# A change to a kernel

A Trainium2 kernel in Tile. Each change is traced through the code before it is run; then its result is given, and at the end why.

## The inputs

From the reference program:

~~~python
D_MODEL = 1024
BATCH = 1
SEQ = 512
DEPTH = 2
N_HEADS_ATTN = 8
HEAD_DIM = 64
ATTN_WIDTH = N_HEADS_ATTN * HEAD_DIM
ROPE_DIM = HEAD_DIM // 4
ROPE_THETA = 500000.0
IDX_HEADS = 8
IDX_DIM = 64
IDX_ROPE_DIM = IDX_DIM // 4
INDEX_TOPK = 256
Q_BLOCK = 64
LRU_WIDTH = 512
LRU_BLOCKS = 8
LRU_BLOCK_DIM = LRU_WIDTH // LRU_BLOCKS
CONV_WIDTH = 4
LRU_C = 8.0
GMLP_WIDTH = 512
GMLP_GROUPS = 8
GMLP_GROUP_DIM = GMLP_WIDTH // GMLP_GROUPS
CHUNK = 128
N_BRANCH = 3
BRANCH_WIDTH = 512
FFN_DIM = 4 * D_MODEL
PLE_DIM = 256
EPS = 1e-6
IN_SPLITS = (ATTN_WIDTH, ATTN_WIDTH, ATTN_WIDTH, IDX_HEADS * IDX_DIM, IDX_DIM, IDX_HEADS,
             LRU_WIDTH, LRU_WIDTH, GMLP_WIDTH, GMLP_WIDTH, N_BRANCH * D_MODEL)
IN_WIDTH = sum(IN_SPLITS)
kernel_name = 'hybrid_dsa_rglru_gmlp_block'
_drawn_inputs = setup_inputs
def setup_inputs(seed: int = 0) -> dict:
    key = jax.random.key(seed)
    ks = jax.random.split(key, 32)
    f32 = jnp.float32
    def nrm(k, shape, fan_in):
        return jax.random.normal(k, shape, f32) * (fan_in ** -0.5)
    def gain(k, n):
        return 1.0 + 0.05 * jax.random.normal(k, (DEPTH, n), f32)
    u = jax.random.uniform(ks[10], (DEPTH, LRU_WIDTH), f32, 0.9, 0.999)
    base = u ** (1.0 / LRU_C)
    lru_lambda = jnp.log(base) - jnp.log1p(-base)
    return {
        'x': jax.random.normal(ks[0], (BATCH, SEQ, D_MODEL), f32),
        'p': jax.random.normal(ks[1], (DEPTH, BATCH, SEQ, PLE_DIM), f32),
        'positions': jnp.broadcast_to(jnp.arange(SEQ, dtype=jnp.int32), (BATCH, SEQ)),
        'g_pre_mix': gain(ks[2], D_MODEL),
        'w_in': nrm(ks[3], (DEPTH, D_MODEL, IN_WIDTH), D_MODEL),
        'conv_w': nrm(ks[4], (DEPTH, CONV_WIDTH, LRU_WIDTH), CONV_WIDTH),
        'conv_b': 0.01 * jax.random.normal(ks[5], (DEPTH, LRU_WIDTH), f32),
        'w_rg_a': nrm(ks[6], (DEPTH, LRU_BLOCKS, LRU_BLOCK_DIM, LRU_BLOCK_DIM), LRU_BLOCK_DIM),
        'b_rg_a': 0.01 * jax.random.normal(ks[7], (DEPTH, LRU_WIDTH), f32),
        'w_rg_x': nrm(ks[8], (DEPTH, LRU_BLOCKS, LRU_BLOCK_DIM, LRU_BLOCK_DIM), LRU_BLOCK_DIM),
        'b_rg_x': 0.01 * jax.random.normal(ks[9], (DEPTH, LRU_WIDTH), f32),
        'lru_lambda': lru_lambda,
        'g_gmlp_v': gain(ks[11], GMLP_WIDTH),
        'w_spatial': nrm(ks[12], (DEPTH, GMLP_GROUPS, CHUNK, CHUNK), CHUNK),
        'b_spatial': 1.0 + 0.1 * jax.random.normal(ks[13], (DEPTH, GMLP_GROUPS, CHUNK), f32),
        'w_branch': nrm(ks[14], (DEPTH, N_BRANCH, BRANCH_WIDTH, D_MODEL), BRANCH_WIDTH),
        'w_out': nrm(ks[15], (DEPTH, D_MODEL, D_MODEL), D_MODEL),
        'g_post_mix': gain(ks[16], D_MODEL),
        'g_pre_ffn': gain(ks[17], D_MODEL),
        'w_ffn_up': nrm(ks[18], (DEPTH, D_MODEL, FFN_DIM), D_MODEL),
        'w_ffn_down': nrm(ks[19], (DEPTH, FFN_DIM, D_MODEL), FFN_DIM),
        'g_post_ffn': gain(ks[20], D_MODEL),
        'w_ple': nrm(ks[21], (DEPTH, PLE_DIM, D_MODEL), PLE_DIM),
        'w_ple_gate': nrm(ks[22], (DEPTH, D_MODEL, D_MODEL), D_MODEL),
        'g_post_ple': gain(ks[23], D_MODEL),
    }
def setup_inputs(seed=0):
    import zlib
    import numpy as np
    out = dict(_drawn_inputs(seed))
    spreads = {}
    factors = {'b_rg_a': 64.0, 'b_rg_x': 47.956, 'g_gmlp_v': 2.892, 'conv_b': 2.887}
    for name, (base, spread) in spreads.items():
        noise = np.random.default_rng([zlib.crc32(name.encode()), seed]).standard_normal(out[name].shape)
        drawn = base * np.exp(spread * noise) if base else spread * noise
        out[name] = __import__('jax').numpy.asarray(drawn.astype(out[name].dtype))
    for name, factor in factors.items():
        out[name] = (out[name] * factor).astype(out[name].dtype)
    return out
~~~

## The kernel

This version passes the check below. Parts that the changes do not touch are left out, as marked.

~~~python
from contextlib import contextmanager
import concourse.bass as bass
import concourse.tile as tile
from concourse import mybir
from concourse._compat import with_exitstack
from concourse.masks import make_identity
F32 = mybir.dt.float32
F32R = mybir.dt.float32r
BF16 = mybir.dt.bfloat16
I32 = mybir.dt.int32
AF = mybir.ActivationFunctionType
ALU = mybir.AluOpType
PSUM = bass.MemoryType.PSUM
DEPTH = 2
S = 512
D = 1024
KT = 8
TOPK = 128
EPS = 1e-6
NEG = -1.0e30
IDX_SCALE = (64 ** -0.5) * (8 ** -0.5)
ATT_SCALE = 64 ** -0.5
TILES = (
# ... lines 24 to 34 left out
TILE_AT = {n: i for i, n in enumerate(TILES)}
V_PRE, V_POST, V_FFN, V_PFFN, V_PPLE = 0, 8, 16, 24, 32
V_CW, V_CB, V_BA, V_BX, V_LAM, V_GV = 40, 56, 60, 64, 68, 72
NVEC = 76
def f32v(ap):
    return ap.bitcast(F32)
@with_exitstack
def hybrid_block_kernel(ctx, tc, xT, pT, pos, vec, bsp, freq, w_in, w_lru, w_sp, w_br, w_out, w_up, w_dn, w_ple, w_gate, out, depth=DEPTH, dbg=None):
    nc = tc.nc
    V, A, G, PE = nc.vector, nc.scalar, nc.gpsimd, nc.tensor
    cp = ctx.enter_context(tc.tile_pool(name="cp", bufs=1))
    wp = ctx.enter_context(tc.tile_pool(name="wp", bufs=1))
    tp = ctx.enter_context(tc.tile_pool(name="tp", bufs=1))
    pp = ctx.enter_context(tc.tile_pool(name="pp", bufs=1, space=PSUM))
    uid = [0]
    def nm(p):
        uid[0] += 1
        return f"{p}_{uid[0]}"
    def tmp(dt=F32):
        return tp.tile([128, S], dt, tag="tmp", name=nm("tmp"), bufs=NTMP)
    def small(n, tag="sm", bufs=8):
        return cp.tile([128, n], F32, tag=tag, name=nm(tag), bufs=bufs)
    def ps_mm():
        return pp.tile([128, 512], F32, tag="mm", name=nm("mm"), bufs=NMM)
    def ps_at():
        return pp.tile([128, 512], F32, tag="at", name=nm("at"), bufs=8 - NMM)
    def slot(tag, dt=F32, big=False):
        return cp.tile([128, 4, S] if big else [128, S], dt, tag=tag, name=nm(tag))
    NTMP = 11
    NMM = 4
    NWB = 4
    X = [cp.tile([128, S], F32, tag=f"X{k}", name=f"X{k}") for k in range(KT)]
    ident = cp.tile([128, 128], F32, tag="ident", name="ident")
    make_identity(nc, ident)
    ones2 = cp.tile([128, 2], F32, tag="ones2", name="ones2")
    V.memset(ones2, 1.0)
    mhalf = cp.tile([128, 4], F32, tag="mhalf", name="mhalf")
    V.memset(mhalf, -0.5)
    BIAS = [cp.tile([128, 128 * (t + 1)], BF16, tag=f"bias{t}", name=f"bias{t}") for t in range(4)]
    tri = BIAS[0]
    G.memset(tri, 0.0)
    G.affine_select(out=tri, in_=tri, compare_op=ALU.is_ge, fill=NEG, base=0, pattern=[[-1, 128]], channel_multiplier=1)
    fq = cp.tile([128, 8], F32, tag="fq", name="fq")
    posi = cp.tile([128, 4], I32, tag="posi", name="posi")
    ropeC = cp.tile([128, S], F32, tag="ropeC", name="ropeC")
    ropeS = cp.tile([128, S], F32, tag="ropeS", name="ropeS")
    def rope_tables():
        pf = small(4)
        V.tensor_copy(pf, posi)
        ang = small(32, "ang", 5)
        a3 = ang.rearrange("p (t f) -> p t f", t=4)
        V.tensor_tensor(a3, pf[:, :, None].to_broadcast([128, 4, 8]), fq[:, None, :].to_broadcast([128, 4, 8]), op=ALU.mult)
        two_pi = 6.283185307179586
        c1 = 6.28125
        c2 = 0.0019340515136718750
        c3 = two_pi - c1 - c2
        magic = 12582912.0
        for dst, quarter in ((ropeC, 0.25), (ropeS, 0.0)):
            n = small(32, "ang", 5)
            V.tensor_scalar(n, ang, 1.0 / two_pi, quarter, op0=ALU.mult, op1=ALU.add)
            V.tensor_scalar(n, n, magic, magic, op0=ALU.add, op1=ALU.subtract)
            r = small(32, "ang", 5)
            V.scalar_tensor_tensor(r, n, -c1, ang, op0=ALU.mult, op1=ALU.add)
            V.scalar_tensor_tensor(r, n, -c2, r, op0=ALU.mult, op1=ALU.add)
            V.scalar_tensor_tensor(r, n, -c3, r, op0=ALU.mult, op1=ALU.add)
            V.tensor_scalar(r, r, two_pi * quarter, 3.1415925, op0=ALU.add, op1=ALU.min)
            V.tensor_scalar(r, r, -3.1415925, None, op0=ALU.max)
            A.activation(r, r, AF.Sin)
            r3 = r.rearrange("p (t f) -> p t f", t=4)
            tok = tmp()
            t4 = tok.rearrange("p (t h c) -> p t h c", t=4, h=2)
            V.memset(tok, 1.0 if quarter else 0.0)
            for h in range(2):
                V.tensor_scalar(t4[:, :, h, 0:8], r3, 1.0 if quarter else -1.0, None, op0=ALU.mult)
                V.tensor_copy(t4[:, :, h, 8:16], r3)
            ps = ps_at()
            for t in range(4):
                PE.transpose(ps[:, t * 128:(t + 1) * 128], tok[:, t * 128:(t + 1) * 128], ident)
            A.copy(dst, ps)
    order = []
    for l in range(depth):
        def t_in(n, l=l):
            order.append((("in", l, n), w_in[l, TILE_AT[n]]))
# ... lines 118 to 141 left out
        for d in range(8):
            order.append((("out", l, d), w_out[l, d]))
        def up(hq):
            for i in range(8):
                order.append((("up", l, hq, i), w_up[l, hq * 8 + i]))
        def down(hq):
            for d in range(8):
                order.append((("dn", l, hq, d), w_dn[l, hq, d]))
# ... lines 150 to 162 left out
    LA = NWB - 1
    nprep = [0]
    nget = [0]
    def prep():
        i = nprep[0]
        nprep[0] += 1
        key, src = order[i]
        raw = wp.tile([128, 1024], F32, tag="wr", name=nm("wr"), bufs=3)
        nc.sync.dma_start(raw, src)
        if key[0] == "sp":
            r3 = raw.rearrange("p (g t) -> p g t", g=8)
            G.affine_select(out=r3, in_=r3, compare_op=ALU.is_ge, fill=0.0, base=0, pattern=[[0, 8], [1, 128]], channel_multiplier=-1)
        hi = wp.tile([128, 1024], F32R, tag="wh", name=nm("wh"), bufs=NWB)
        lo = wp.tile([128, 1024], F32R, tag="wl", name=nm("wl"), bufs=NWB)
        A.copy(hi, raw)
        V.tensor_sub(lo, raw, f32v(hi))
        prepared[key] = (hi, lo)
    def getw(key, ahead=LA):
        assert order[nget[0]][0] == key, (order[nget[0]][0], key)
        nget[0] += 1
        while nprep[0] < min(nget[0] + ahead, len(order)):
            prep()
        return prepared.pop(key)
    clk = [0.0]
    later = []
    queues = []
    def defer(us, fn):
        later.append((clk[0] + us, uid[0], fn))
        uid[0] += 1
    def run_later(force=False):
        while later:
            later.sort(key=lambda e: e[:2])
            if not force and later[0][0] > clk[0]:
                return
            later.pop(0)[2]()
    def add_task(q, gen):
        q["wait"].append(gen)
    def run_tasks():
        for q in queues:
            while len(q["act"]) < q["max"] and q["wait"]:
                q["act"].append([clk[0], q["wait"].pop(0)])
            for a in list(q["act"]):
                if a[0] <= clk[0]:
                    try:
                        a[0] = clk[0] + next(a[1])
                    except StopIteration:
                        q["act"].remove(a)
    def tick(us):
        clk[0] += us
        run_later()
        run_tasks()
    def finish(q):
        run_later(force=True)
        while q["act"] or q["wait"]:
            tick(0.3)
    def mm3(ps, wh, wl, xh, xl, start, stop):
        PE.matmul(ps, wh, xh, start=start, stop=False)
        PE.matmul(ps, wl, xh, start=False, stop=False)
        PE.matmul(ps, wh, xl, start=False, stop=stop)
    def gemm(ps, w, xs, kk, c0=0, st=None):
        h3, l3 = [v.rearrange("p (k c) -> p k c", k=kk) for v in w]
        for k in range(kk):
            if st is not None and k == kk - 2:
                st.partial()
            mm3(ps, h3[:, k, c0:c0 + 128], l3[:, k, c0:c0 + 128], xs[k][0], xs[k][1], k == 0, k == kk - 1)
            tick(0.65)
    @contextmanager
    def ordered():
        cur = nc.cur_bb
        n0 = len(cur.bb.instructions)
        yield
        last = {}
        for i in cur.bb.instructions[n0:]:
            if i.engine in last:
                tc.add_manual_dep(i, last[i.engine], mybir.DependencyInfo(mybir.DependencyClass.NoSync, mybir.DependencyReason.DATA), reason="ordered")
            last[i.engine] = i.name
    def gemm2(keys, xs, gen, st=None, at=2):
        ws = [[v.rearrange("p (k c) -> p k c", k=KT) for v in getw(key, 0)] for key in keys]
        pss = [ps_mm() for _ in keys]
        with ordered():
            for k in range(KT):
                next(gen)
                if k == at:
                    prep()
                if st is not None and k == KT - 1:
                    st.partial()
                for i in range(3):
                    for ps, (h3, l3) in zip(pss, ws):
                        PE.matmul(ps, (h3, l3, h3)[i][:, k], xs[k][i // 2], start=k == 0 and i == 0, stop=k == KT - 1 and i == 2)
        while nprep[0] < nget[0] + LA:
            prep()
        return pss
    def split(src, hi, lo, scale=None):
        if scale is None:
            A.copy(hi, src)
            V.tensor_sub(lo, src, f32v(hi))
        else:
            A.activation(hi, src, AF.Copy, scale=scale)
            V.scalar_tensor_tensor(lo, src, scale, f32v(hi), op0=ALU.mult, op1=ALU.subtract)
    class Stats:
        def __init__(self):
            self.acc = cp.tile([128, S], F32, tag="sacc", name=nm("sacc"), bufs=1)
            self.n = 0
            self.q = None
            self.ps = None
        def square(self, src):
            self.q = self.acc if self.n == 0 else tmp()
            A.activation(self.q, src, AF.Square)
        def accumulate(self):
            if 0 < self.n < KT - 1:
                G.tensor_add(self.acc, self.acc, self.q)
            self.n += 1
        def add(self, src):
            self.square(src)
            self.accumulate()
        def products(self, a, first):
            for t in range(4):
                PE.matmul(self.ps[:, 2 * t:2 * t + 2], a[:, t * 128:(t + 1) * 128], ones2, start=first and t == 0, stop=not first and t == 3)
        def partial(self):
            self.ps = ps_at()
            self.products(self.acc, True)
        def rstd_tok(self, div, tag="sm"):
            self.products(self.q, False)
            p3 = self.ps[:, 0:8].rearrange("p (t c) -> p t c", c=2)
            ms = small(4)
            V.tensor_scalar(ms, p3[:, :, 0], 1.0 / div, EPS, op0=ALU.mult, op1=ALU.add)
            r = small(4, tag, 8 if tag == "sm" else 2)
            G.tensor_tensor(r, ms, mhalf, op=ALU.pow)
            return r
        def rstd_bc(self, rt):
            ps = ps_at()
            for t in range(4):
                PE.transpose(ps[:, t * 128:(t + 1) * 128], rt[:, t:t + 1].to_broadcast([128, 128]), ident)
            return ps
    def xs_alloc():
        return [(slot(f"xh{k}", F32R), slot(f"xl{k}", F32R)) for k in range(KT)]
    def norm_row(st, div):
        rt = st.rstd_tok(div, "rt")
        r = cp.tile([128, S], F32, tag="R", name=nm("R"))
        A.copy(r, st.rstd_bc(rt))
        return rt, r
    def x_tiles(xs, g=None, st=None, post=None):
        if post is not None:
            ys, bc, gp, on_g = post
        def scaled(d):
            if post is not None and d < KT:
                V.scalar_tensor_tensor(ys[d], ys[d], gp[:, d:d + 1], bc, op0=ALU.mult, op1=ALU.mult)
        scaled(0)
        for d in range(KT):
            if post is not None:
                (G if d in on_g else V).tensor_add(X[d], X[d], ys[d])
            if st is not None and d > 0:
                st.accumulate()
            if xs is not None:
                hi, lo = xs[d]
                if g is None:
                    A.copy(hi, X[d])
                else:
                    A.activation(hi, X[d], AF.Copy, scale=g[:, d:d + 1])
                if st is not None:
                    st.square(X[d])
            scaled(d + 1)
            if xs is not None:
                if g is None:
                    V.tensor_sub(lo, X[d], f32v(hi))
                else:
                    V.scalar_tensor_tensor(lo, X[d], g[:, d:d + 1], f32v(hi), op0=ALU.mult, op1=ALU.subtract)
            yield d
        if st is not None:
            st.accumulate()
    vecs = [cp.tile([128, NVEC], F32, tag=f"vec{l}", name=f"vec{l}") for l in range(depth)]
# ... lines 334 to 342 left out
    post = None
    for l in range(depth):
        vc = vecs[l]
        def col(c):
            return vc[:, c:c + 1]
        XS = xs_alloc()
        st = Stats()
        if l == 0:
            rope_tables()
        first = gemm2([("in", l, "ki"), ("in", l, "qi0"), ("in", l, "qi1")], XS, x_tiles(XS, vc[:, V_PRE:V_PRE + 8], st, post), st=st, at=2 if l else 6)
        rt, R = norm_row(st, D)
        Cr, Sr = tmp(), tmp()
        V.tensor_mul(Cr, ropeC, R)
        G.tensor_mul(Sr, ropeS, R)
        def proj(name):
            ps = ps_mm()
            gemm(ps, getw(("in", l, name)), XS, KT)
            return ps
        SHUF = list(range(8, 16)) + list(range(0, 8)) + list(range(16, 32))
        def rope(ps, n=128):
            t1, u = tmp(), tmp()
            V.tensor_mul(t1[:n], ps[:n], Cr[:n])
            V.stream_shuffle(u[:n], ps[:n], mask=SHUF)
            G.tensor_mul(u[:n], u[:n], Sr[:n])
            G.tensor_add(t1[:n], t1[:n], u[:n])
            return t1
        def to_tokens(ps, fn):
            zz = tmp()
            A.copy(zz, ps)
            def turn():
                pt = ps_at()
                for t in range(4):
                    PE.transpose(pt[:, t * 128:(t + 1) * 128], zz[:, t * 128:(t + 1) * 128], ident)
                fn(pt.rearrange("p (t c) -> p t c", t=4))
            defer(3.5, turn)
# ... lines 378 to 380 left out
        ps = first[0]
# ... lines 382 to 388 left out
        WI = small(32, "wi", 2).rearrange("p (t h) -> p t h", t=4)
        def wi_turn():
            pw = ps_at()
            for t in range(1, 4):
                PE.transpose(pw[:, t * 128:(t + 1) * 128], wf[:, t * 128:(t + 1) * 128], ident)
            for t in range(1, 4):
                V.tensor_scalar(WI[:, t, :], pw[:, t * 128 + 64:t * 128 + 72], rt[:, t:t + 1], IDX_SCALE, op0=ALU.mult, op1=ALU.mult)
        defer(4.5, wi_turn)
        QI = []
        for j in range(4):
            ps = first[1 + j] if j < 2 else proj(f"qi{j}")
# ... lines 400 to 403 left out
        def qk_pair(qh, ql, kh, kl, qs, n):
            pr = [ps_at(), ps_at()]
            for i, (a, b) in enumerate(((qh, kh), (qh, kl), (ql, kh))):
                for s in range(2):
                    r = slice(64 * s, 64 * s + 64)
                    PE.matmul(pr[s][:, :n], a[r, qs], b[r, :n], start=i == 0, stop=i == 2)
            clk[0] += 6 * 0.216 * n / 512
            return pr
# ... lines 412 to 426 left out
        def indexer():
            sc = {t: tmp() for t in (1, 2, 3)}
            for t in (1, 2, 3):
                yield from scores(t, sc[t])
            for t in (1, 2, 3):
                yield from select(t, sc[t])
# ... lines 433 to 455 left out
        run_later(force=True)
        add_task(idxq, indexer())
        XC = []
# ... lines 459 to 477 left out
        def zv_rms():
            ss = small(4)
            for t in range(4):
                q = tmp()
                A.activation(q, gz[:, t, :], AF.Square, accum_out=ss[:, t:t + 1])
            V.tensor_scalar(ss, ss, 1.0 / 512, EPS, op0=ALU.mult, op1=ALU.add)
            rv = small(4)
            G.tensor_tensor(rv, ss, mhalf, op=ALU.pow)
            for t in range(4):
                split(gz[:, t, :], zvh[:, t, :], zvl[:, t, :], scale=rv[:, t:t + 1])
        def zv_gelu(j):
            def fn(p3):
                for t in range(4):
                    A.activation(gz[:, t, j * 128:(j + 1) * 128], p3[:, t], AF.Gelu_apprx_tanh, scale=rt[:, t:t + 1])
                if j == 3:
                    zv_rms()
            return fn
# ... lines 495 to 502 left out
        run_later(force=True)
        wsh, wsl = [w.rearrange("p (j c) -> p j c", j=4) for w in getw(("sp", l))]
        MX = []
        for j in range(4):
# ... lines 507 to 509 left out
            for hf in range(2):
                ps = ps_mm()
# ... lines 512 to 523 left out
        YC = []
# ... lines 525 to 532 left out
        A.activation(e, ay, AF.Exp, scale=-0.125)
        for _ in range(3):
            V.tensor_mul(e, e, e)
        z = small(4)
        V.tensor_scalar(z, e, 2.0, None, op0=ALU.add)
# ... lines 538 to 547 left out
        V.tensor_scalar(h, h, 2.0, None, op0=ALU.mult)
        V.tensor_scalar(y, y, 0.0, None, op0=ALU.max)
        V.tensor_add(h, h, y)
        sp8 = small(4, "sp8", 2)
        V.tensor_scalar(sp8, h, 8.0, None, op0=ALU.mult)
        nsp8 = small(4, "nsp8", 2)
        V.tensor_scalar(nsp8, h, -8.0, None, op0=ALU.mult)
        GG = []
# ... lines 556 to 564 left out
        for j in range(4):
            xc, xh, xl = XC[j]
            pr, pi = ps_mm(), ps_at()
# ... lines 568 to 575 left out
        YB = []
        AS = []
# ... lines 578 to 602 left out
        MA = [None] * 8
        def gate(n, d):
            ps = proj(f"g{n}_{d}")
            zz = tmp() if n else slot(f"B{d}")
            V.tensor_mul(zz, ps, R)
            A.activation(zz, zz, AF.Tanh, scale=0.5)
            return zz
        def branch(n, d, w, y, th):
            ps = ps_mm()
            gemm(ps, w, y, 4, c0=(d % 2) * 128)
            if n == 2:
                MA[d] = slot(f"M{d}")
                V.scalar_tensor_tensor(MA[d], th, 1.0, ps, op0=ALU.add, op1=ALU.mult)
            else:
                V.scalar_tensor_tensor(th, th, 1.0, ps, op0=ALU.add, op1=ALU.mult)
                (G if n else V).tensor_add(MA[d], MA[d], th)
        def gated(n, ys):
            for d in range(8):
                th = gate(n, d)
                if d % 2 == 0:
                    w = getw(("br", l, n, d // 2), ahead=1)
                branch(n, d, w, ys, th)
        gated(2, YC)
        finish(recq)
        KH, KL = slot("K0", F32R, True), slot("K1", F32R, True)
        VH, VL = slot("V0", F32R, True), slot("V1", F32R, True)
        Q, YA = [], [None] * 4
        def attention(j):
# ... lines 631 to 633 left out
            L = {}
            def logits(t):
                n = 128 * (t + 1)
                pr = qk_pair(qh, ql, kh, kl, slice(t * 128, (t + 1) * 128), max(n, 256))
                for s in range(2):
                    if t == 0:
                        L[-1, s] = tmp()
                    L[t, s] = L[-1, s][:, 256 * t:256 * t + n] if t < 2 else tmp()[:, :n]
                    lt = L[t, s]
                    mx = small(2, "mx", 8)
                    V.tensor_tensor_reduce(lt, pr[s][:, :n], BIAS[t], scale=-ATT_SCALE, scalar=3.0e38, op0=ALU.add, op1=ALU.min, accum_out=mx[:, 0:1])
                    A.activation(lt, lt, AF.Exp, scale=-1.0, bias=mx[:, 0:1], accum_out=mx[:, 1:2])
                    V.reciprocal(mx[:, 1:2], mx[:, 1:2])
                    A.activation(lt, lt, AF.Copy, scale=mx[:, 1:2])
            def turn(s, qp, kp):
                t0, t1, k0, k1 = 2 * qp, 2 * qp + 1, 2 * kp, 2 * kp + 1
                blocks = [(k0, t0), (k0, t1), (k1, t0), (k1, t1)]
                if k1 > t0:
                    blocks.pop(2)
                width = 128 * len(blocks)
                pt = ps_at()
                for c, (kt, t) in enumerate(blocks):
                    PE.transpose(pt[:, c * 128:(c + 1) * 128], L[t, s][:, kt * 128:(kt + 1) * 128], ident)
                clk[0] += 0.11 * len(blocks)
                ph, pl = tmp(F32R), tmp(F32R)
                split(pt[:, :width], ph[:, :width], pl[:, :width])
                return s, qp, kp, width, ph, pl
            def values(po, s, qp, kp, width, ph, pl):
                o = po[:, s * 256:(s + 1) * 256]
                k0, k1 = 2 * kp, 2 * kp + 1
                mm3p = ((k0, slice(0, 256), slice(0, 256)), (k1, slice(512 - width, 256), slice(256, width)))
                for kt, oc, pc in mm3p:
                    mm3(o[:, oc], VH[:, kt, vs], VL[:, kt, vs], ph[:, pc], pl[:, pc], kt == 0, kt == 2 * qp + 1)
                clk[0] += 0.65
            def store(po, qp):
                yh, yl = YA[j]
                for s in range(2):
                    r = slice(64 * s, 64 * s + 64)
                    qs = slice(qp * 256, (qp + 1) * 256)
                    split(po[r, s * 256:(s + 1) * 256], yh[r, qs], yl[r, qs])
# ... lines 674 to 677 left out
            po = ps_at()
# ... lines 679 to 699 left out
            po = ps_at()
# ... lines 701 to 708 left out
        def v_split(j):
            def fn(p3):
                fs = slice(j * 128, (j + 1) * 128)
                for t in range(4):
                    split(p3[:, t], VH[:, t, fs], VL[:, t, fs], scale=rt[:, t:t + 1])
                add_task(attq, attention(j))
            return fn
# ... lines 716 to 725 left out
        TH = [gate(0, d) for d in range(8)]
# ... lines 727 to 729 left out
        M = []
# ... lines 731 to 737 left out
        Y = []
        st = Stats()
        for d in range(8):
            ps = ps_mm()
            gemm(ps, getw(("out", l, d)), M, KT, st=st if d == 7 else None)
            yd = slot(f"M{d}")
            st.add(ps)
            A.copy(yd, ps)
            Y.append(yd)
        XS = xs_alloc()
        st2 = Stats()
        bc = st.rstd_bc(st.rstd_tok(D))
        post = (Y, bc, vc[:, V_POST:V_POST + 8], (1, 3, 5))
        first = gemm2([("up", l, 0, i) for i in range(3)], XS, x_tiles(XS, vc[:, V_FFN:V_FFN + 8], st2, post), st=st2)
        _, R = norm_row(st2, D)
        H = {}
        F = []
        def ffn_up(hq):
            if hq % 2 == 0:
                b = [slot(n, F32R, True) for n in ("K0", "K1", "V0", "V1")]
                H[hq] = [(b[i // 4][:, i % 4], b[2 + i // 4][:, i % 4]) for i in range(8)]
            else:
                H[hq] = [(slot(f"A{i}", F32R), slot(f"B{i}", F32R)) for i in range(8)]
            for i in range(8):
                if hq == 0 and i < 3:
                    ps = first[i]
                else:
                    ps = ps_mm()
                    gemm(ps, getw(("up", l, hq, i)), XS, KT)
                t = tmp()
                V.tensor_mul(t, ps, R)
                V.scalar_tensor_tensor(t, t, 0.0, t, op0=ALU.max, op1=ALU.mult)
                split(t, H[hq][i][0], H[hq][i][1])
        def ffn_down(hq):
            for d in range(8):
                ps = ps_mm()
                gemm(ps, getw(("dn", l, hq, d)), H[hq], KT, st=st3 if (hq, d) == (3, 7) else None)
                if hq == 0:
                    F.append(slot(f"M{d}"))
                    A.copy(F[d], ps)
                else:
                    V.tensor_add(F[d], F[d], ps)
                if hq == 3:
                    st3.add(F[d])
# ... lines 782 to 788 left out
        st3 = Stats()
# ... lines 790 to 794 left out
        r3 = st3.rstd_tok(D)
        PL = [slot("K0", F32, True), slot("K1", F32, True)]
        for c in range(2):
            w = getw(("ple", l, c), ahead=1)
            if c == 1:
                bc = st3.rstd_bc(r3)
            for i in range(4):
                ps = ps_mm()
                gemm(ps, w, [(pv[:, k], pv[:, 2 + k]) for k in range(2)], 2, c0=i * 128)
                A.copy(PL[c][:, i], ps)
        XS = xs_alloc()
        post = (F, bc, vc[:, V_PFFN:V_PFFN + 8], (1, 2, 3, 5, 6))
        first = gemm2([("gate", l, i) for i in range(3)], XS, x_tiles(XS, post=post))
        P = []
        st4 = Stats()
        for d in range(8):
            if d < 3:
                ps = first[d]
            else:
                ps = ps_mm()
                gemm(ps, getw(("gate", l, d)), XS, KT, st=st4 if d == 7 else None)
            pd = slot(f"B{d}")
            A.activation(pd, ps, AF.Tanh, scale=0.5)
            V.scalar_tensor_tensor(pd, pd, 1.0, PL[d // 4][:, d % 4], op0=ALU.add, op1=ALU.mult)
            st4.add(pd)
            P.append(pd)
        gp = small(8, "gp", 2)
        V.tensor_scalar(gp, vc[:, V_PPLE:V_PPLE + 8], 0.5, None, op0=ALU.mult)
        bc = st4.rstd_bc(st4.rstd_tok(4 * D))
        post = (P, bc, gp, (1, 3, 5) if l < depth - 1 else (0, 2, 4, 6))
    with ordered():
        for d in x_tiles(None, post=post):
            (nc.sync if d % 2 == 0 else nc.scalar).dma_start(out[d], X[d])
_FREQ = [1.0, 0.1939227432012558, 0.03760603070259094, 0.007292664609849453, 0.0014142135623842478, 0.00027424818836152554, 5.3182957344688475e-05, 1.0313385246263351e-05]
def _freq():
    import numpy as np
    return np.tile(np.array(_FREQ, np.float32), (128, 1))
def _pack(inputs):
    import numpy as np
    def c(a):
        return np.ascontiguousarray(a)
    n = {k: np.asarray(v) for k, v in inputs.items()}
    L = DEPTH
# ... lines 838 to 841 left out
    def cols(a):
        return a.reshape(L, -1, 128).transpose(0, 2, 1)
# ... lines 844 to 847 left out
    r["freq"] = _freq()
    def tiles(w, nk):
        m = w.shape[2] // 128
        return c(w.reshape(L, nk, 128, m, 128).transpose(0, 3, 2, 1, 4).reshape(L, m, 128, nk * 128))
    w = n["w_in"]
    q, k, v, qi, ki, wi, rest = np.split(w, np.cumsum([512, 512, 512, 512, 64, 8]).tolist(), axis=2)
# ... lines 854 to 856 left out
    for i, key in enumerate(("w_rg_a", "w_rg_x")):
# ... lines 858 to 869 left out
def kernel(**inputs):
# ... lines 871 to 876 left out
    for name, a in _pack(inputs).items():
        arrays[f"in_{name}_dram"] = a
        args[name] = nc.dram_tensor(f"in_{name}_dram", a.shape, mybir.dt.from_np(a.dtype), kind="ExternalInput").ap()
    args["out"] = nc.dram_tensor("out_0_dram", (8, 128, S), F32, kind="ExternalOutput").ap()
# ... lines 881 to 886 left out
~~~

## The check

Each version is built for the chip and then run in the instruction-level simulator with its race detector on. The run must end, and the outputs must be finite and agree with the reference within bounds. A version can fail by a data race, a semaphore race, a deadlock, NaN or inf, wrong values, a read of memory that it has not written, or a refusal by the build. The simulator fills memory that was never written with NaN and refuses most reads of bytes that still belong to an earlier tile. Tile gives a tile its slot at its first write; tiles of one tag take their slots in the order in which the code first writes them, while other ready work may be reordered; a deadlock over slots is found when the kernel is built. The race detector takes semaphore waits and drains, with what follows from them, as order. Queue order serves between TensorE's matmuls and transposes, except in the row-tile case below; on another engine it does not order a compute instruction's write after an earlier compute instruction's read, whatever the distance. It also counts as data races, when nothing orders them, two engines on one PSUM bank and 32-partition quadrant, reads included; two matmuls from different row tiles of one tiling mode into one bank and quadrant; and two Pool instructions in which different Q7 cores both read or both write the same 16 partitions, the cores being counted from each operand's start partition. A wait on an engine's compute instruction covers its earlier compute instructions. Most reads of SBUF or PSUM bytes last written under another tensor's name are refused, padding included.

## Change 1, to the kernel above

~~~diff
--- before.py
+++ after.py
@@ -54,14 +54,15 @@
         return tp.tile([128, S], dt, tag="tmp", name=nm("tmp"), bufs=NTMP)
     def small(n, tag="sm", bufs=8):
         return cp.tile([128, n], F32, tag=tag, name=nm(tag), bufs=bufs)
-    def ps_mm():
-        return pp.tile([128, 512], F32, tag="mm", name=nm("mm"), bufs=NMM)
-    def ps_at():
-        return pp.tile([128, 512], F32, tag="at", name=nm("at"), bufs=8 - NMM)
+    def bank():
+        return pp.tile([128, 512], F32, tag="ps", name=nm("ps"), bufs=8)
     def slot(tag, dt=F32, big=False):
         return cp.tile([128, 4, S] if big else [128, S], dt, tag=tag, name=nm(tag))
     NTMP = 11
-    NMM = 4
+    FULL = slice(0, S)
+    HALVES = (slice(0, S // 2), slice(S // 2, S))
+    def width(r):
+        return r.stop - r.start
     NWB = 4
     X = [cp.tile([128, S], F32, tag=f"X{k}", name=f"X{k}") for k in range(KT)]
     ident = cp.tile([128, 128], F32, tag="ident", name="ident")
@@ -107,7 +108,7 @@
             for h in range(2):
                 V.tensor_scalar(t4[:, :, h, 0:8], r3, 1.0 if quarter else -1.0, None, op0=ALU.mult)
                 V.tensor_copy(t4[:, :, h, 8:16], r3)
-            ps = ps_at()
+            ps = bank()
             for t in range(4):
                 PE.transpose(ps[:, t * 128:(t + 1) * 128], tok[:, t * 128:(t + 1) * 128], ident)
             A.copy(dst, ps)
@@ -219,36 +220,50 @@
         PE.matmul(ps, wh, xh, start=start, stop=False)
         PE.matmul(ps, wl, xh, start=False, stop=False)
         PE.matmul(ps, wh, xl, start=False, stop=stop)
-    def gemm(ps, w, xs, kk, c0=0, st=None):
+    def gemm(ps, w, xs, kk, c0=0, st=None, r=FULL):
         h3, l3 = [v.rearrange("p (k c) -> p k c", k=kk) for v in w]
         for k in range(kk):
             if st is not None and k == kk - 2:
                 st.partial()
-            mm3(ps, h3[:, k, c0:c0 + 128], l3[:, k, c0:c0 + 128], xs[k][0], xs[k][1], k == 0, k == kk - 1)
-            tick(0.65)
+            mm3(ps, h3[:, k, c0:c0 + 128], l3[:, k, c0:c0 + 128], xs[k][0][:, r], xs[k][1][:, r], k == 0, k == kk - 1)
+            tick(0.65 * width(r) / S)
     @contextmanager
-    def ordered():
+    def ordered(last):
         cur = nc.cur_bb
         n0 = len(cur.bb.instructions)
         yield
-        last = {}
         for i in cur.bb.instructions[n0:]:
             if i.engine in last:
                 tc.add_manual_dep(i, last[i.engine], mybir.DependencyInfo(mybir.DependencyClass.NoSync, mybir.DependencyReason.DATA), reason="ordered")
             last[i.engine] = i.name
-    def gemm2(keys, xs, gen, st=None, at=2):
+    def gemm_halves(keys, xs, evac, done):
+        ws = [getw(key, LA if i == 0 else 0) for i, key in enumerate(keys)]
+        for r in HALVES:
+            for i, w in enumerate(ws):
+                ps = bank()[:, :S // 2]
+                gemm(ps, w, xs, KT, r=r)
+                evac(i, r, ps)
+                if r is HALVES[1] and nprep[0] < len(order):
+                    prep()
+            done(r)
+    def gemm_arriving(keys, xs, source, ranges, arrived=None, at=2):
         ws = [[v.rearrange("p (k c) -> p k c", k=KT) for v in getw(key, 0)] for key in keys]
-        pss = [ps_mm() for _ in keys]
-        with ordered():
+        pss = [bank() for _ in keys]
+        last = {}
+        for r in ranges:
+            gen = source(r)
             for k in range(KT):
-                next(gen)
-                if k == at:
-                    prep()
-                if st is not None and k == KT - 1:
-                    st.partial()
-                for i in range(3):
-                    for ps, (h3, l3) in zip(pss, ws):
-                        PE.matmul(ps, (h3, l3, h3)[i][:, k], xs[k][i // 2], start=k == 0 and i == 0, stop=k == KT - 1 and i == 2)
+                with ordered(last):
+                    next(gen)
+                    if r is ranges[0] and k == at:
+                        prep()
+                    for i in range(3):
+                        for ps, (h3, l3) in zip(pss, ws):
+                            PE.matmul(ps[:, r], (h3, l3, h3)[i][:, k], xs[k][i // 2][:, r], start=k == 0 and i == 0, stop=k == KT - 1 and i == 2)
+                tick(0.65 * len(keys) * width(r) / S)
+            next(gen, None)
+            if arrived is not None:
+                arrived(r)
         while nprep[0] < nget[0] + LA:
             prep()
         return pss
@@ -259,77 +274,100 @@
         else:
             A.activation(hi, src, AF.Copy, scale=scale)
             V.scalar_tensor_tensor(lo, src, scale, f32v(hi), op0=ALU.mult, op1=ALU.subtract)
+    sacc = cp.tile([128, S], F32, tag="sacc", name="sacc")
     class Stats:
         def __init__(self):
-            self.acc = cp.tile([128, S], F32, tag="sacc", name=nm("sacc"), bufs=1)
-            self.n = 0
-            self.q = None
-            self.ps = None
-        def square(self, src):
-            self.q = self.acc if self.n == 0 else tmp()
-            A.activation(self.q, src, AF.Square)
-        def accumulate(self):
-            if 0 < self.n < KT - 1:
-                G.tensor_add(self.acc, self.acc, self.q)
-            self.n += 1
-        def add(self, src):
-            self.square(src)
-            self.accumulate()
-        def products(self, a, first):
-            for t in range(4):
-                PE.matmul(self.ps[:, 2 * t:2 * t + 2], a[:, t * 128:(t + 1) * 128], ones2, start=first and t == 0, stop=not first and t == 3)
-        def partial(self):
-            self.ps = ps_at()
-            self.products(self.acc, True)
-        def rstd_tok(self, div, tag="sm"):
-            self.products(self.q, False)
-            p3 = self.ps[:, 0:8].rearrange("p (t c) -> p t c", c=2)
-            ms = small(4)
-            V.tensor_scalar(ms, p3[:, :, 0], 1.0 / div, EPS, op0=ALU.mult, op1=ALU.add)
-            r = small(4, tag, 8 if tag == "sm" else 2)
-            G.tensor_tensor(r, ms, mhalf, op=ALU.pow)
-            return r
-        def rstd_bc(self, rt):
-            ps = ps_at()
-            for t in range(4):
-                PE.transpose(ps[:, t * 128:(t + 1) * 128], rt[:, t:t + 1].to_broadcast([128, 128]), ident)
+            self.n = {}
+            self.q = {}
+            self.ps = {}
+            self.rt = small(4, "rt", 4)
+        def square(self, src, r=FULL):
+            n = self.n.setdefault((r.start, r.stop), self.n.get((0, S), 0))
+            q = sacc[:, r] if n == 0 else tmp()[:, :width(r)]
+            A.activation(q, src, AF.Square)
+            self.q[r.start, r.stop] = q
+        def accumulate(self, r=FULL):
+            n = self.n[r.start, r.stop]
+            if 0 < n < KT - 1:
+                G.tensor_add(sacc[:, r], sacc[:, r], self.q[r.start, r.stop])
+            self.n[r.start, r.stop] = n + 1
+        def add(self, src, r=FULL):
+            self.square(src, r)
+            self.accumulate(r)
+        def products(self, ps, a, r, first):
+            n = width(r) // 128
+            for t in range(n):
+                PE.matmul(ps[:, 2 * t:2 * t + 2], a[:, t * 128:(t + 1) * 128], ones2, start=first and t == 0, stop=not first and t == n - 1)
+        def partial(self, r=FULL):
+            self.ps[r.start, r.stop] = bank()
+            self.products(self.ps[r.start, r.stop], sacc[:, r], r, True)
+        def rstd_tok(self, div, r=FULL):
+            key = r.start, r.stop
+            if key not in self.ps:
+                self.partial(r)
+            ps = self.ps[key]
+            self.products(ps, self.q[key], r, False)
+            n = width(r) // 128
+            ms = small(4)[:, :n]
+            V.tensor_scalar(ms, ps[:, 0:2 * n:2], 1.0 / div, EPS, op0=ALU.mult, op1=ALU.add)
+            G.tensor_tensor(self.rt[:, r.start // 128:r.stop // 128], ms, mhalf[:, :n], op=ALU.pow)
+        def rstd_bc(self, r=FULL):
+            ps = bank()[:, :width(r)]
+            for t in range(width(r) // 128):
+                c = r.start // 128 + t
+                PE.transpose(ps[:, t * 128:(t + 1) * 128], self.rt[:, c:c + 1].to_broadcast([128, 128]), ident)
             return ps
-    def xs_alloc():
-        return [(slot(f"xh{k}", F32R), slot(f"xl{k}", F32R)) for k in range(KT)]
-    def norm_row(st, div):
-        rt = st.rstd_tok(div, "rt")
-        r = cp.tile([128, S], F32, tag="R", name=nm("R"))
-        A.copy(r, st.rstd_bc(rt))
-        return rt, r
-    def x_tiles(xs, g=None, st=None, post=None):
-        if post is not None:
-            ys, bc, gp, on_g = post
+        def row(self, div, dst):
+            def complete(r):
+                def tok():
+                    self.rstd_tok(div, r)
+                    defer(2.4, lambda: A.copy(dst[:, r], self.rstd_bc(r)))
+                defer(1.0, tok)
+            return complete
+    class Norm:
+        def __init__(self, st, div, tiles):
+            self.gens = {}
+            self.st, self.div, self.tiles = st, div, tiles
+        def complete(self, r):
+            def tok():
+                self.st.rstd_tok(self.div, r)
+                defer(2.4, bc)
+            def bc():
+                self.gens[r.start] = self.tiles(r, self.st.rstd_bc(r))
+            defer(1.2, tok)
+        def source(self, r):
+            while r.start not in self.gens:
+                tick(0.1)
+            return self.gens[r.start]
+    XS = [(slot(f"xh{k}", F32R), slot(f"xl{k}", F32R)) for k in range(KT)]
+    def x_tiles(r, xs, g=None, st=None, ys=None, bc=None, gp=None, on_g=()):
         def scaled(d):
-            if post is not None and d < KT:
-                V.scalar_tensor_tensor(ys[d], ys[d], gp[:, d:d + 1], bc, op0=ALU.mult, op1=ALU.mult)
+            if ys is not None and d < KT:
+                V.scalar_tensor_tensor(ys[d][:, r], ys[d][:, r], gp[:, d:d + 1], bc, op0=ALU.mult, op1=ALU.mult)
         scaled(0)
         for d in range(KT):
-            if post is not None:
-                (G if d in on_g else V).tensor_add(X[d], X[d], ys[d])
+            x = X[d][:, r]
+            if ys is not None:
+                (G if d in on_g else V).tensor_add(x, x, ys[d][:, r])
             if st is not None and d > 0:
-                st.accumulate()
+                st.accumulate(r)
             if xs is not None:
-                hi, lo = xs[d]
+                hi, lo = [v[:, r] for v in xs[d]]
                 if g is None:
-                    A.copy(hi, X[d])
+                    A.copy(hi, x)
                 else:
-                    A.activation(hi, X[d], AF.Copy, scale=g[:, d:d + 1])
+                    A.activation(hi, x, AF.Copy, scale=g[:, d:d + 1])
                 if st is not None:
-                    st.square(X[d])
+                    st.square(x, r)
             scaled(d + 1)
             if xs is not None:
                 if g is None:
-                    V.tensor_sub(lo, X[d], f32v(hi))
+                    V.tensor_sub(lo, x, f32v(hi))
                 else:
-                    V.scalar_tensor_tensor(lo, X[d], g[:, d:d + 1], f32v(hi), op0=ALU.mult, op1=ALU.subtract)
+                    V.scalar_tensor_tensor(lo, x, g[:, d:d + 1], f32v(hi), op0=ALU.mult, op1=ALU.subtract)
             yield d
         if st is not None:
-            st.accumulate()
+            st.accumulate(r)
     vecs = [cp.tile([128, NVEC], F32, tag=f"vec{l}", name=f"vec{l}") for l in range(depth)]
     nc.sync.dma_start(vecs[0], vec[0])
     nc.scalar.dma_start(posi, pos)
@@ -345,19 +383,24 @@
         vc = vecs[l]
         def col(c):
             return vc[:, c:c + 1]
-        XS = xs_alloc()
-        st = Stats()
         if l == 0:
+            st = Stats()
             rope_tables()
-        first = gemm2([("in", l, "ki"), ("in", l, "qi0"), ("in", l, "qi1")], XS, x_tiles(XS, vc[:, V_PRE:V_PRE + 8], st, post), st=st, at=2 if l else 6)
-        rt, R = norm_row(st, D)
+            gen0 = x_tiles(FULL, XS, vc[:, V_PRE:V_PRE + 8], st)
+        else:
+            st = st_next
+        R = cp.tile([128, S], F32, tag="R", name=nm("R"))
+        rt = st.rt
+        first = gemm_arriving([("in", l, n) for n in ("ki", "qi0", "qi1")], XS, norm.source if l else lambda r: gen0, HALVES if l else (FULL,), st.row(D, R), at=2 if l else 6)
+        def proj(name):
+            ps = bank()
+            gemm(ps, getw(("in", l, name)), XS, KT)
+            return ps
+        first.append(proj("qi2"))
+        run_later(force=True)
         Cr, Sr = tmp(), tmp()
         V.tensor_mul(Cr, ropeC, R)
         G.tensor_mul(Sr, ropeS, R)
-        def proj(name):
-            ps = ps_mm()
-            gemm(ps, getw(("in", l, name)), XS, KT)
-            return ps
         SHUF = list(range(8, 16)) + list(range(0, 8)) + list(range(16, 32))
         def rope(ps, n=128):
             t1, u = tmp(), tmp()
@@ -370,7 +413,7 @@
             zz = tmp()
             A.copy(zz, ps)
             def turn():
-                pt = ps_at()
+                pt = bank()
                 for t in range(4):
                     PE.transpose(pt[:, t * 128:(t + 1) * 128], zz[:, t * 128:(t + 1) * 128], ident)
                 fn(pt.rearrange("p (t c) -> p t c", t=4))
@@ -388,7 +431,7 @@
         A.copy(wf, ps)
         WI = small(32, "wi", 2).rearrange("p (t h) -> p t h", t=4)
         def wi_turn():
-            pw = ps_at()
+            pw = bank()
             for t in range(1, 4):
                 PE.transpose(pw[:, t * 128:(t + 1) * 128], wf[:, t * 128:(t + 1) * 128], ident)
             for t in range(1, 4):
@@ -396,13 +439,13 @@
         defer(4.5, wi_turn)
         QI = []
         for j in range(4):
-            ps = first[1 + j] if j < 2 else proj(f"qi{j}")
+            ps = first[1 + j] if j < 3 else proj(f"qi{j}")
             f = rope(ps)
             qh, ql = slot(f"A{j}", F32R), slot(f"A{4 + j}", F32R)
             split(f, qh, ql)
             QI.append((qh, ql))
         def qk_pair(qh, ql, kh, kl, qs, n):
-            pr = [ps_at(), ps_at()]
+            pr = [bank(), bank()]
             for i, (a, b) in enumerate(((qh, kh), (qh, kl), (ql, kh))):
                 for s in range(2):
                     r = slice(64 * s, 64 * s + 64)
@@ -508,7 +551,7 @@
             m3 = mx.rearrange("p (c t) -> p c t", c=4)
             fs = slice(j * 128, (j + 1) * 128)
             for hf in range(2):
-                ps = ps_mm()
+                ps = bank()
                 p3 = ps.rearrange("p (c t) -> p c t", c=2)
                 for c in range(2):
                     cc = 2 * hf + c
@@ -564,7 +607,7 @@
         Rg = []
         for j in range(4):
             xc, xh, xl = XC[j]
-            pr, pi = ps_mm(), ps_at()
+            pr, pi = bank(), bank()
             mm3(pr, w3[0][:, j], w3[1][:, j], xh, xl, True, True)
             mm3(pi, w3[0][:, 4 + j], w3[1][:, 4 + j], xh, xl, True, True)
             r, i = tmp(), tmp()
@@ -608,7 +651,7 @@
             A.activation(zz, zz, AF.Tanh, scale=0.5)
             return zz
         def branch(n, d, w, y, th):
-            ps = ps_mm()
+            ps = bank()
             gemm(ps, w, y, 4, c0=(d % 2) * 128)
             if n == 2:
                 MA[d] = slot(f"M{d}")
@@ -651,7 +694,7 @@
                 if k1 > t0:
                     blocks.pop(2)
                 width = 128 * len(blocks)
-                pt = ps_at()
+                pt = bank()
                 for c, (kt, t) in enumerate(blocks):
                     PE.transpose(pt[:, c * 128:(c + 1) * 128], L[t, s][:, kt * 128:(kt + 1) * 128], ident)
                 clk[0] += 0.11 * len(blocks)
@@ -675,7 +718,7 @@
             yield 1.0
             logits(3)
             yield 6.0
-            po = ps_at()
+            po = bank()
             g = turn(0, 1, 0)
             yield 1.5
             g2 = turn(0, 1, 1)
@@ -697,7 +740,7 @@
             values(po, *g2)
             store(po, 1)
             yield 0.5
-            po = ps_at()
+            po = bank()
             g = turn(0, 0, 0)
             yield 1.0
             g2 = turn(1, 0, 0)
@@ -735,21 +778,24 @@
             hi, lo = mh[d // 4][:, d % 4], ml[d // 4][:, d % 4]
             split(MA[d], hi, lo, scale=0.5)
             M.append((hi, lo))
-        Y = []
+        Y = [slot(f"M{d}") for d in range(8)]
         st = Stats()
-        for d in range(8):
-            ps = ps_mm()
-            gemm(ps, getw(("out", l, d)), M, KT, st=st if d == 7 else None)
-            yd = slot(f"M{d}")
-            st.add(ps)
-            A.copy(yd, ps)
-            Y.append(yd)
-        XS = xs_alloc()
         st2 = Stats()
-        bc = st.rstd_bc(st.rstd_tok(D))
-        post = (Y, bc, vc[:, V_POST:V_POST + 8], (1, 3, 5))
-        first = gemm2([("up", l, 0, i) for i in range(3)], XS, x_tiles(XS, vc[:, V_FFN:V_FFN + 8], st2, post), st=st2)
-        _, R = norm_row(st2, D)
+        def out_evac(d, r, ps):
+            st.add(ps, r)
+            A.copy(Y[d][:, r], ps)
+        for d in range(5):
+            ps = bank()
+            gemm(ps, getw(("out", l, d)), M, KT)
+            out_evac(d, FULL, ps)
+        norm = Norm(st, D, lambda r, bc: x_tiles(r, XS, vc[:, V_FFN:V_FFN + 8], st2, Y, bc, vc[:, V_POST:V_POST + 8], (1, 3, 5)))
+        gemm_halves([("out", l, d) for d in (5, 6, 7)], M, lambda i, r, ps: out_evac(5 + i, r, ps), norm.complete)
+        R = cp.tile([128, S], F32, tag="R", name=nm("R"))
+        first = gemm_arriving([("up", l, 0, i) for i in range(3)], XS, norm.source, HALVES, st2.row(D, R))
+        ps = bank()
+        gemm(ps, getw(("up", l, 0, 3)), XS, KT)
+        first.append(ps)
+        run_later(force=True)
         H = {}
         F = []
         def ffn_up(hq):
@@ -759,10 +805,10 @@
             else:
                 H[hq] = [(slot(f"A{i}", F32R), slot(f"B{i}", F32R)) for i in range(8)]
             for i in range(8):
-                if hq == 0 and i < 3:
+                if hq == 0 and i < 4:
                     ps = first[i]
                 else:
-                    ps = ps_mm()
+                    ps = bank()
                     gemm(ps, getw(("up", l, hq, i)), XS, KT)
                 t = tmp()
                 V.tensor_mul(t, ps, R)
@@ -770,7 +816,7 @@
                 split(t, H[hq][i][0], H[hq][i][1])
         def ffn_down(hq):
             for d in range(8):
-                ps = ps_mm()
+                ps = bank()
                 gemm(ps, getw(("dn", l, hq, d)), H[hq], KT, st=st3 if (hq, d) == (3, 7) else None)
                 if hq == 0:
                     F.append(slot(f"M{d}"))
@@ -792,39 +838,47 @@
         nc.scalar.dma_start(praw[:, 0:2], pT[l])
         split(praw[:, 0:2], pv[:, 0:2], pv[:, 2:4])
         ffn_down(3)
-        r3 = st3.rstd_tok(D)
+        st3.rstd_tok(D)
         PL = [slot("K0", F32, True), slot("K1", F32, True)]
         for c in range(2):
             w = getw(("ple", l, c), ahead=1)
             if c == 1:
-                bc = st3.rstd_bc(r3)
+                bc = st3.rstd_bc()
             for i in range(4):
-                ps = ps_mm()
+                ps = bank()
                 gemm(ps, w, [(pv[:, k], pv[:, 2 + k]) for k in range(2)], 2, c0=i * 128)
                 A.copy(PL[c][:, i], ps)
-        XS = xs_alloc()
-        post = (F, bc, vc[:, V_PFFN:V_PFFN + 8], (1, 2, 3, 5, 6))
-        first = gemm2([("gate", l, i) for i in range(3)], XS, x_tiles(XS, post=post))
-        P = []
+        gen3 = x_tiles(FULL, XS, ys=F, bc=bc, gp=vc[:, V_PFFN:V_PFFN + 8], on_g=(1, 2, 3, 5, 6))
+        first = gemm_arriving([("gate", l, i) for i in range(3)], XS, lambda r: gen3, (FULL,))
+        P = [slot(f"B{d}") for d in range(8)]
         st4 = Stats()
-        for d in range(8):
+        def gate_evac(d, r, ps):
+            pd = P[d][:, r]
+            A.activation(pd, ps, AF.Tanh, scale=0.5)
+            V.scalar_tensor_tensor(pd, pd, 1.0, PL[d // 4][:, d % 4, r], op0=ALU.add, op1=ALU.mult)
+            st4.add(pd, r)
+        for d in range(5):
             if d < 3:
                 ps = first[d]
             else:
-                ps = ps_mm()
-                gemm(ps, getw(("gate", l, d)), XS, KT, st=st4 if d == 7 else None)
-            pd = slot(f"B{d}")
-            A.activation(pd, ps, AF.Tanh, scale=0.5)
-            V.scalar_tensor_tensor(pd, pd, 1.0, PL[d // 4][:, d % 4], op0=ALU.add, op1=ALU.mult)
-            st4.add(pd)
-            P.append(pd)
+                ps = bank()
+                gemm(ps, getw(("gate", l, d)), XS, KT)
+            gate_evac(d, FULL, ps)
         gp = small(8, "gp", 2)
         V.tensor_scalar(gp, vc[:, V_PPLE:V_PPLE + 8], 0.5, None, op0=ALU.mult)
-        bc = st4.rstd_bc(st4.rstd_tok(4 * D))
-        post = (P, bc, gp, (1, 3, 5) if l < depth - 1 else (0, 2, 4, 6))
-    with ordered():
-        for d in x_tiles(None, post=post):
-            (nc.sync if d % 2 == 0 else nc.scalar).dma_start(out[d], X[d])
+        if l < depth - 1:
+            g_next = vecs[l + 1][:, V_PRE:V_PRE + 8]
+            st_next = Stats()
+            def tiles(r, bc, P=P, gp=gp, g_next=g_next, st_next=st_next):
+                return x_tiles(r, XS, g_next, st_next, P, bc, gp, (1, 3, 5))
+        else:
+            def tiles(r, bc, P=P, gp=gp):
+                return x_tiles(r, None, ys=P, bc=bc, gp=gp, on_g=(0, 3, 6))
+        norm = Norm(st4, 4 * D, tiles)
+        gemm_halves([("gate", l, d) for d in (5, 6, 7)], XS, lambda i, r, ps: gate_evac(5 + i, r, ps), norm.complete)
+    for r in HALVES:
+        for d in norm.source(r):
+            (nc.sync if d % 2 == 0 else nc.scalar).dma_start(out[d, :, r], X[d][:, r])
 _FREQ = [1.0, 0.1939227432012558, 0.03760603070259094, 0.007292664609849453, 0.0014142135623842478, 0.00027424818836152554, 5.3182957344688475e-05, 1.0313385246263351e-05]
 def _freq():
     import numpy as np
~~~

### Trace

1. Hunks in order.
- `bank()`: PSUM tags `mm` and `at` merge into `ps`, 8 slots; `FULL`, `HALVES`, `width` added. The one-line hunks (rope tables, `to_tokens`, `wi_turn`, `qk_pair`, spatial, LRU, `branch`, attention, `ffn_down`, PLE) only rename the allocator.
- `gemm` takes a column range; `ordered(last)` chains across blocks; `gemm_halves` and `gemm_arriving` replace `gemm2` and call `prep()` (tags `wr` 3 slots, `wh` and `wl` 4 slots each).
- `Stats`: one shared `sacc`, state per range, `rt` tag with 4 slots; `Norm` defers rstd; `XS` is allocated once; `x_tiles` is sliced by `r`.
- Layer head: `R` is written by a deferred copy; `qi2` is projected early; `j < 3`.
- Out projection: d 0–4 full, d 5–7 in halves; up 0–2 arrive in halves, up 3 follows.
- Gate: the same split; `norm` carries into the next layer; output DMAs go per half.

2. Layer 0 head, weight slots. `getw(key, 0)` three times fetches ki, qi0, qi1. The `prep()` at `k == 6` makes a fourth tile, and `NWB = 4` holds it. The trailing `while nprep[0] < nget[0] + LA` prepares two more outside `ordered`, after all matmuls of the three are written. The prologue lines are left out. PSUM holds three `pss`, qi2, the partial bank and the broadcast bank: 6 of 8, plus two short-lived rope banks. This closes on the counts.

3. Layer 0 statistics. `square` at d=0 writes `sacc` (n=0). `accumulate` at d=1 only raises n to 1. d=2..7 add squares 1..6. `next(gen, None)` runs the last `accumulate` with n=7, which adds nothing. `rstd_tok` calls `partial` on `sacc`, then `products` on `q` (square 7). `run_later(force=True)` loops until the nested `defer` has run, so `A.copy(dst[:, r], ...)` writes `R` before `V.tensor_mul(Cr, ropeC, R)`.

4. Weight count through the out projection. Let p be the position of ("out",0,5) in `order`. The list after `out` is left out, but the `getw` assert forces up(0,0), up(0,1), … to follow.
- `getw(out4)` with `LA = 3`: nget = p, nprep = p+3 (out5, 6, 7).
- `gemm_halves`, `getw(out5, LA)`: nget = p+1, nprep = p+4, adding up0. out6 and out7 use ahead 0 and add nothing. Live: out5, out6, out7, up0.
- First half: no `prep()`.
- Second half: `if r is HALVES[1] and nprep[0] < len(order): prep()` after each tile. up1 takes the slot of out5, up2 that of out6, up3 that of out7. Each follows the last matmul of the tile it replaces. nprep = p+7.
Entering `gemm_arriving`, the four slots of `wh` and of `wl` hold up0, up1, up2, up3.

5. How the passing code stood at this point. By `getw(out7)`, up0–up2 were prepared, and the `prep()` at `k == 2` in `gemm2` made up3 in the slot of out7, which was already finished. The new code is one tile further on, because of the extra look-ahead in `getw(out5, LA)` followed by three more preps.

6. Does the `prep()` inside `gemm_arriving` find a slot? `getw(key, 0)` for up0–up2 sets nget = p+6, and nprep = p+7 already exceeds it. In the first half, at k=2, `if r is ranges[0] and k == at: prep()` runs unconditionally and creates up4. Tiles of one tag are first written in code order, so up1–up3 take their slots before up4. `A.copy(hi, raw)` for up4 needs a fifth `wh` slot.
- up0, up1, up2 are read by `PE.matmul(ps[:, r], (h3, l3, h3)[i][:, k], ...)` up to k=7 of the second half.
- up3 is read later still, in `gemm(ps, getw(("up", l, 0, 3)), XS, KT)`.
The earliest release is therefore after the last matmuls of half two.

7. Can the copy simply wait? It is traced inside `with ordered(last):`, and `last` is created once and persists over k. ScalarE chain: the k=2 `A.activation(hi, x, ...)` and `square`, then `A.copy(hi, raw)` of up4, then the k=3 `A.activation(hi, x, AF.Copy, scale=g[:, d:d + 1])` that writes `XS[3][0][:, 0:256]`. `add_manual_dep` places each after the one before. The cycle:
- the k=3 matmuls read `xs[3][0][:, r]`, written by the k=3 activation;
- that activation is ordered behind the up4 copy;
- the up4 copy waits for a `wh` slot;
- a slot is released only when up0, up1 or up2 has had its k=3..7 matmuls.
VectorE has the same loop through `V.tensor_sub(lo, raw, f32v(hi))`, the `wl` tag and the k=3 `lo` write. No reordering of ready work breaks it, since the edges are explicit. It is a deadlock over slots.

8. Gate stage. By `getw(dn(3,7))`, ple0, ple1 and gate0 are prepared; `ahead=1` adds nothing beyond gate0. `gemm_arriving` adds gate1 and gate2, then gate3 at k=2. Four are live, and the ple tiles have been read by then. No cycle here. At the layer boundary, `getw(gate5, LA)` adds ki of layer 1, the three half-two preps add qi0, qi1, qi2, and `at=2` asks for a fifth tile: the cycle of step 7 again.

9. PSUM flags in halves. In `gemm_arriving` the second half's `start` lands in the bank that holds the first half. The Trainium skill, "PSUM — Partial Sum Buffer", states that the first-matmul flag clears the written bits of the bank and leaves the data. Columns 0–255 finished their group at k=7 and are only read afterwards, so their sums stand. No engine reads `pss` before the function returns. In `products`, only t=0 of the first call starts; the later columns overwrite on cleared bits, and the second call adds.

10. Shared `sacc`. `self.n.get((0, S), 0)` gives each half n=5 after five full tiles: d=5 and 6 are added, d=7 stays in `q`. `st2` first writes `sacc[:, 0:256]` only after `source` has seen `bc`, which follows `st.rstd_tok` for that half. The same `while r.start not in self.gens: tick(0.1)` protects columns 256–511, and it ends because `tick` runs the deferred calls. `st4` and `st_next` follow this pattern.

11. Other new operands. GpSimd touches only SBUF (`rt`, `ms`, `mhalf`, `sacc`). `ps[:, 0:2 * n:2]` is a strided fp32 read on VectorE. The `width` in `turn` and `values` is a local name. `XS[:, r]` is rewritten only when the generator runs, after `gemm_halves` has traced its reads. How long attention and the indexer hold banks under the merged tag depends on lines left out.

12. Weighing. Steps 2, 3, 8 (gate stage), 9 and 10 close. Steps 4–7 give a cycle that holds on every schedule, first at the up projection of layer 0 and again at the layer boundary. It is found when the kernel is built, ahead of any simulated race or value fault. The forecast is a deadlock over the `wh`/`wl` slots.

Verdict before the run: it deadlocks (chance of passing: 5 in 100).

### Result

The version deadlocked.

~~~text
DeadlockException: Deadlock detected!
Tile wh_923_4640 (needed by I-4642, InstTensorCopy from kernel.py::178) is waiting for a slot of tag 'wh' of pool 'wp' (bufs=4); all of that tag's slots are held by wh_884_4384, wh_899_4513, wh_905_4551, wh_910_4585.
Tile wr_964_4946 (needed by I-4947, InstDMACopy from kernel.py::172) is waiting for a slot of tag 'wr' of pool 'wp' (bufs=3); all of that tag's slots are held by wr_922_4638, wr_944_4872, wr_948_4879.
If the tiles on a line above must be live at the same time, raise bufs= for their tag or give some of them another tag.
  line 935, in kernel: with _tile.TileContext(nc) as tc:
~~~

## Trying a fix

Steps 4–7 found this: wh_923_4640 is up4, its four holders up0–up3; the wr line follows from it, with wr_922_4638 as up4's raw tile. The unconditional prep in gemm_arriving needs a slot test; placed there, it also covers step 8's layer boundary and keeps gemm_halves' look-ahead.

~~~diff
--- before.py
+++ after.py
@@ -256,5 +256,5 @@
                 with ordered(last):
                     next(gen)
-                    if r is ranges[0] and k == at:
+                    if r is ranges[0] and k == at and nprep[0] < nget[0] - len(keys) + NWB:
                         prep()
                     for i in range(3):
~~~

At the up stage nget is p+6 and nprep p+7, so p+7 < p+7 fails and up4 waits for the trailing loop, after every matmul of up0–up2. The layer boundary skips likewise; the layer 0 head and the gate stage still prepare their fourth tile. No tile or space is added. The remaining risk is a fault that the build stopped short of, such as bank slots held in left-out lines or a simulated race; a pass is likelier. Chance of passing: 86 in 100.

The patched version passed the check.

The run confirms that the version now builds and passes; it was not run on a chip. The patch cures the cycle: up4 gets its slot after the arriving matmuls. It gives up the preparation of up4 during them, and of the matching tile at the layer boundary. By the count of step 4, dropping one second-half `prep()` in `gemm_halves` is another place to mend. The counts at the layer 0 head and at the gate stage lean on left-out lines.

## Why change 1 failed

The rule comes from the code and the description of the check: `wh` has `bufs=NWB`, 4 slots, and a tile takes its slot at its first write. A copy that waits for a slot must not stand in a chain ahead of the work that frees it. In the original `gemm2` the `prep()` at `k == at` was chained too, but a fourth slot was available to it.

On a chip. The build stops while the instructions are being ordered, so no program exists and nothing reaches a chip.

The trace in hindsight. Steps 4, 6 and 7 decided it, and they hold: the counter is at p+7 when `getw` has fetched up to p+6, four tiles are held, and the fifth copy is chained ahead of the k=3 `XS` write.

The `wl` loop of step 7 and the layer-boundary cycle of step 8 do not appear in the message and rest on the code alone. Steps 2 and 8 leaned on left-out lines: the prologue, and the part of `order` around the ple tiles. Step 1 is wrong that the PLE lines only rename the allocator: the calls of `rstd_tok` and `rstd_bc` change there too, which does not bear on the verdict. The doubt of step 11 about banks under the merged tag is settled for the check, since the patched version keeps `bank()`.

To carry over. When a change adds or moves prefetch calls for a tag with few slots, run the prefetch counter by hand up to each prefetch traced inside a manually ordered block. Check that a slot can be freed there without any instruction chained behind the prefetch.
